# A change to a kernel

A Trainium2 kernel in Tile. Each change is traced through the code before it is run; then its result is given, and at the end why.

## The inputs

From the reference program:

~~~python
D_MODEL = 1024
BATCH = 1
SEQ = 256
DEPTH = 2
N_MIXERS = 2
N_A_LAYERS = (DEPTH + 1) // 2
N_B_LAYERS = DEPTH // 2
HGRN_EXPAND = 128
HGRN_HEADS = D_MODEL // HGRN_EXPAND
HGRN_FDIM = HGRN_HEADS * HGRN_EXPAND
HGRN_IDIM = D_MODEL // HGRN_HEADS
HGRN_CHUNK = 64
ATTN_HEADS = 8
ATTN_HEAD_DIM = D_MODEL // ATTN_HEADS
MOBA_BLOCK = 256
MOBA_TOPK = 3
MOBA_QCHUNK = 32
REL_BUCKETS = 32
REL_MAX_DISTANCE = 1024
D_FF = -(-(8 * D_MODEL) // (3 * 256)) * 256
RMS_EPS = 1e-6
kernel_name = "hgrn2_moba_interleaved_hybrid"
_drawn_inputs = setup_inputs
def setup_inputs(seed: int = 0) -> dict:
    key = jax.random.key(seed)
    ks = jax.random.split(key, 14)
    nrm = lambda k, shape, fan_in: jax.random.normal(k, shape, jnp.float32) * (fan_in ** -0.5)
    gain = lambda k, shape: 1.0 + 0.02 * jax.random.normal(k, shape, jnp.float32)
    return {
        "x": jax.random.normal(ks[0], (BATCH, SEQ, D_MODEL), jnp.float32),
        "norm_mix": gain(ks[1], (DEPTH, D_MODEL)),
        "norm_ffn": gain(ks[2], (DEPTH, D_MODEL)),
        "hgrn_w_in": nrm(ks[3], (N_A_LAYERS, D_MODEL, 2 * HGRN_FDIM + 2 * D_MODEL), D_MODEL),
        "hgrn_lb_logits": 1.0 + 0.1 * jax.random.normal(ks[4], (N_A_LAYERS + 1, HGRN_FDIM), jnp.float32),
        "hgrn_out_norm": gain(ks[5], (N_A_LAYERS, D_MODEL)),
        "hgrn_w_out": nrm(ks[6], (N_A_LAYERS, D_MODEL, D_MODEL), D_MODEL),
        "moba_w_in": nrm(ks[7], (N_B_LAYERS, D_MODEL, 3 * D_MODEL), D_MODEL),
        "moba_w_out": nrm(ks[8], (N_B_LAYERS, D_MODEL, D_MODEL), D_MODEL),
        "rel_bias_table": 0.5 * jax.random.normal(ks[9], (REL_BUCKETS, ATTN_HEADS), jnp.float32),
        "ffn_w13": nrm(ks[10], (DEPTH, D_MODEL, 2 * D_FF), D_MODEL),
        "ffn_w2": nrm(ks[11], (DEPTH, D_FF, D_MODEL), D_FF),
        "final_norm": gain(ks[12], (D_MODEL,)),
    }
def setup_inputs(seed=0):
    import zlib
    import numpy as np
    out = dict(_drawn_inputs(seed))
    spreads = {}
    factors = {'norm_mix': 3.82,
     'norm_ffn': 2.915,
     'hgrn_lb_logits': 6.041,
     'hgrn_out_norm': 4.554,
     'final_norm': 2.883}
    for name, (base, spread) in spreads.items():
        noise = np.random.default_rng([zlib.crc32(name.encode()), seed]).standard_normal(out[name].shape)
        drawn = base * np.exp(spread * noise) if base else spread * noise
        out[name] = __import__('jax').numpy.asarray(drawn.astype(out[name].dtype))
    for name, factor in factors.items():
        out[name] = (out[name] * factor).astype(out[name].dtype)
    return out
~~~

## The kernel

This version passes the check below. Parts that the changes do not touch are left out, as marked.

~~~python
from contextlib import ExitStack
import concourse.bass as bass
import concourse.tile as tile
from concourse import mybir
from concourse._compat import with_exitstack
from concourse.masks import make_identity
FT = mybir.dt.float32
FR = mybir.dt.float32r
I32 = mybir.dt.int32
U8 = mybir.dt.uint8
AF = mybir.ActivationFunctionType
OP = mybir.AluOpType
P = 128
S = 256
D = 1024
DFF = 2816
NH = 8
KT = D // P
FTN = DFF // P
EPS = 1e-6
SCALE = float(P) ** -0.5
MASKED = -1.0e30
MAGIC = 0x5F3759DF
CHUNK = 1024
# ... lines 25 to 31 stand in the diff
def quad(layer, k):
    return [("ffn_w2", layer, k + a, 512 * b, 512) for a, b in ((0, 1), (1, 0), (1, 1), (0, 0))]
def weight_plan():
    plan = []
# ... lines 36 to 42 left out
    def column(name, layer, c0, ks=range(KT)):
        for k in ks:
            plan.append((name, layer, k, c0, P))
# ... lines 46 to 55 left out
    def ffn(layer):
# ... lines 57 to 68 left out
        last = [(k, nh) for k in range(FTN - 4, FTN) for nh in range(2)]
        for k, nh in last if layer else sorted(last, key=lambda p: p[::-1]):
            plan.append(("ffn_w2", layer, k, 512 * nh, 512))
    token_major("hgrn_w_in", 2 * D)
# ... lines 73 to 79 stand in the diff
    for h in range(NH):
        column("moba_w_in", 0, P * h)
        column("moba_w_in", 0, D + P * h)
    all_rows("moba_w_out")
# ... lines 84 to 88 left out
class Buf:
    def __init__(self, ring):
        self.ring, self.tile, self.readers, self.writers, self.held = ring, None, [], [], False
    def __getitem__(self, i):
        return self.tile[i]
class Ring:
    def __init__(self, make, bufs):
        self.make, self.bufs, self.past = make, bufs, []
    def new(self, held=False):
# ... lines 98 to 103 stand in the diff
    def new(self, held=False):
        b = Buf(self)
        b.held = held
        return b
    def first(self, order):
        best = None
        for s in self.slots:
            t = None if not s[2] else 0.0 if s[1] is None else order.done(s[1])
            if t is not None and (best is None or t < best[0]):
                best = t, s
        return best
# ... lines 115 to 119 left out
class Order:
# ... lines 121 to 123 left out
    def __init__(self):
        self.clock = {"V": 0.0, "A": 0.0, "G": 0.0, "S": 0.0}
        self.now = 0.0
        self.tile = 0.0
        self.dma = 0.0
        self.wait = {"V": [], "A": [], "G": [], "S": [], "T": []}
        self.seq = 0
    def op(self, eng, cost, fn, reads=(), writes=(), alloc=(), due=0.0, nbytes=0, early=None):
        o = Op()
        o.early = self.EARLY if early is None else early
        o.after, o.lag = None, 0.0
        o.eng, o.cost, o.fn, o.alloc, o.nbytes = eng, cost, fn, tuple(alloc), nbytes
        o.due, o.end, o.seq = self.tile + due, None, self.seq
        self.seq += 1
        deps = []
        for b in reads:
            deps += b.writers
        for b in writes:
            deps += b.readers
        o.deps = [d for d in dict.fromkeys(deps)]
        for b in reads:
            b.readers.append(o)
        for b in tuple(writes) + o.alloc:
            b.writers.append(o)
        self.wait[eng].append(o)
        return o
# ... lines 150 to 222 left out
    def need(self, cond):
        for _ in range(20000):
# ... lines 225 to 235 left out
        raise RuntimeError([(o.eng, o.due, o.fn) for w in self.wait.values() for o in w][:20])
# ... lines 237 to 251 left out
    def flush(self):
        while any(self.wait.values()):
            self.pump()
            self.now += 25.0
def cv(n, fast=False):
    return ((n / 2 if fast else n) + 66) / 0.96
def ca(n, ptr=0):
    return n / 1.2 + 93 + 93 * ptr
def cg(n):
    return 150 + 2.1 * n
def ct(n):
    return 4 * max(n, P) / 2.4 + 3
MM = 109.2
@with_exitstack
def hybrid_trunk(ctx: ExitStack, tc: tile.TileContext, wts, xT, par, gfin, tab, onehot, masks, out):
    nc = tc.nc
    V, A, G, T = nc.vector, nc.scalar, nc.gpsimd, nc.tensor
    ctx.enter_context(tc.manual_schedule())
    sb = ctx.enter_context(tc.tile_pool(name="sb", bufs=1))
    ps = ctx.enter_context(tc.tile_pool(name="ps", bufs=4, space=bass.MemoryType.PSUM))
    dr = ctx.enter_context(tc.tile_pool(name="dr", bufs=1, space=bass.MemoryType.DRAM))
    od = Order()
    rings = {}
    def cut(b, off, *dims):
        t = b.tile if hasattr(b, "ring") else b
        return bass.AP(tensor=t.tensor, offset=t.offset + off, ap=[list(t.ap[0])] + [list(d) for d in dims])
    def ring(tag, shape, bufs, dt=FT):
        if tag not in rings:
            rings[tag] = Ring(lambda: sb.tile(shape, dt, name=tag, tag=tag, bufs=bufs), bufs)
        return rings[tag]
    def new(tag, shape, bufs=1, dt=FT, held=False):
        return ring(tag, shape, bufs, dt).new(held)
    def alias(tag, other, shape, dt=FT):
        o = rings[other]
        rings[tag] = Ring(lambda: sb.tile(shape, dt, name=tag, tag=other, bufs=o.bufs), o.bufs)
        rings[tag].past = o.past
    def lay_out():
        sb.tile([P, 96], FT, name="lead")
        for t in ("whi", "wlo"):
            ring(t, [P, SUB], NSUB, FR).make()
        sb.tile([P, 48], FT, name="gap")
# ... lines 293 to 301 stand in the diff
        return b
    for g in "AB":
        rings["ps" + g] = Ring(lambda g=g: ps.tile([P, 512], FT, name="ps" + g, tag=g, bufs=4), 4)
# ... lines 305 to 313 left out
    class Mark:
        def __init__(self, end):
            self.end = end
    def wrote(b):
        b.writers = [Mark(od.now)]
    plan = weight_plan()
    RAW, NSUB = 6, 6
    lay_out()
    rings["raw"] = Slots([sb.tile([P, SUB], FT, name=f"raw{i}") for i in range(RAW)])
# ... lines 323 to 334 left out
    subs, at, then = [], 0, []
# ... lines 336 to 339 left out
    for si, (_, n) in enumerate(segs):
# ... lines 341 to 372 left out
                ws["A"] = od.op("V", cv(n, True), lambda h=h, r=src, n=n: V.tensor_copy(h[:, :n], r[:, :n]), reads=[src], alloc=[h],
                      due=due - 10)
# ... lines 375 to 377 left out
            ov = od.op("V", cv(n), lambda h=h, lo=lo, r=src, o=o, n=n: V.tensor_tensor(
                lo[:, :n], r[:, o:o + n], h[:, :n].bitcast(FT), op=OP.subtract), reads=[src, h], alloc=[lo], due=due + .01)
# ... lines 380 to 392 left out
    diffs, sums, splits = {}, {}, []
# ... lines 394 to 399 left out
        od.op("V", cv(512), lambda: V.tensor_tensor(d.tile, a[:, :512], a[:, 512:], op=OP.subtract), reads=[a], alloc=[d],
              due=due - 1)
# ... lines 402 to 404 left out
        od.op("V", cv(SUB), lambda: V.tensor_tensor(halves(t.tile), halves(a.tile), cut(b, 512, (-512, 2), (1, 512)),
                                                    op=OP.add), reads=[a, b], alloc=[t],
              due=due - 8 if quads[si] == FTN - 6 else due + 1)
        if quads[si] == FTN - 6:
            od.op("V", cv(SUB), lambda: V.tensor_tensor(b.tile, a.tile, b.tile, op=OP.add), reads=[a], writes=[b],
                  due=due - 7).deps.append(loads[si + 1])
            return
        c0 = segs[si][0]
        od.op("G", 1000, lambda: nc.gpsimd.dma_start(b.tile, wts[c0 // CHUNK], accum_op=OP.add), writes=[b],
              nbytes=2 * 524288, due=due + 1)
    class Piece:
        def __init__(self, i, c, n):
            self.i, self.c, self.n = i, c, n
# ... lines 418 to 447 left out
    def mm(o, a, b, start=False, stop=False):
        T.matmul(o, a, b, start=start, stop=stop, skip_group_check=True)
    class X:
        def __init__(self, tag, k, bufs=2):
            self.h = new(f"{tag}h{k}", [P, S], bufs, FR, held=True)
            self.l = new(f"{tag}l{k}", [P, S], bufs, FR, held=True)
# ... lines 454 to 461 left out
        def free(self):
            for b in (self.h, self.l):
                b.held = False
                b.readers.append(Mark(od.now))
    def mm_w(o, w, x, start=False, stop=False):
        mm(o, w.hi, x.hi, start=start)
# ... lines 468 to 470 left out
        mm(o, w.hi, x.lo, stop=stop)
        od.main(MM, 1)
        od.pump()
    def mm_x(o, x, w, tt, start=False, stop=False, cost=2 * MM, tiles=2.0):
# ... lines 475 to 488 left out
    ones = ones128[:, 0:1]
# ... lines 490 to 494 left out
    for _ in range(8):
# ... lines 496 to 498 left out
    od.now = 1000.0
    pv = fixed("pv", [P, 8, KT])
    class Issued:
        def __init__(self, si):
            self.si = si
# ... lines 504 to 507 left out
    od.op("S", 60, lambda: A.dma_start(pv.tile, par), writes=[pv], nbytes=32768, due=-100)
# ... lines 509 to 519 left out
    bt = new("bt", [P, NH * 3 * P])
    bt.tile = bt.ring.make()
    def inside(tag, c0, n, bufs, b=bt):
        turn = [0]
        def make():
            turn[0] += 1
            c = c0 + n * ((turn[0] - 1) % bufs)
# ... lines 527 to 537 stand in the diff
    oh = fixed("oh", [33, NOH])
    tb = fixed("tb", [33, NH])
    V.memset(tb[32:33, :], MASKED)
    for z in (od.op("S", 60, lambda: nc.sync.dma_start(oh.tile, onehot), writes=[oh], nbytes=60000, due=100),
              od.op("S", 60, lambda: nc.sync.dma_start(tb[:32, :], tab), writes=[tb], nbytes=4000, due=100)):
        z.deps.append(Issued(13))
    gain = lambda i: pv[:, i, :]
    def split_x(x, k, g, due):
        hi, lo, h = x[k].h, x[k].l, hb[k]
        od.op("A", ca(S, 1), lambda: A.activation(hi.tile, hT[:, k, :], AF.Copy, scale=gain(g)[:, k:k + 1]),
              reads=[h, pv], alloc=[hi], due=due)
        od.op("V", 396, lambda: V.scalar_tensor_tensor(lo.tile, hT[:, k, :], gain(g)[:, k:k + 1], hi.tile.bitcast(FT),
                                                       op0=OP.mult, op1=OP.subtract),
              reads=[h, pv, hi], alloc=[lo], due=due + .1)
    class Stats:
        def __init__(self):
            self.acc = None
        def add(self, fn, n, bs, due):
            if self.acc is None:
                self.acc = a = new("sqacc", [P, 512], 2)
                od.op("A", ca(n), lambda: A.activation(a[:, :n], fn(), AF.Square), reads=bs, alloc=[a], due=due)
            else:
                a = self.acc
                s = new("sq", [P, 512], 2)
# ... lines 562 to 591 stand in the diff
            c = bank(g)
            def spread():
                for tt in range(2):
                    T.transpose(c[:, tt * P:tt * P + P], y[:, tt:tt + 1].to_broadcast([P, P]), ident)
            od.op("T", 220, spread, reads=[y], alloc=[c], due=due, early=700.0)
            self.row = r = new("rrow", [P, S], 2)
            od.op("A", ca(S), lambda: A.activation(r.tile, c[:, :S], AF.Copy), reads=[c], alloc=[r], due=due - 40)
# ... lines 599 to 603 left out
            od.op("V", cv(512), lambda: V.tensor_tensor(t.tile, flat(), row.tile.unsqueeze(1).to_broadcast([P, 2, S]),
                                                        op=OP.mult), reads=[b, row], alloc=[t], due=due)
            od.op("V", cv(512), lambda: V.tensor_tensor(h2, t.tile, h2, op=OP.add), reads=[t], writes=hb[2 * i:2 * i + 2], due=due)
        else:
            od.op("V", cv(512), lambda: V.tensor_tensor(h2, flat(), h2, op=OP.add), reads=[b], writes=hb[2 * i:2 * i + 2], due=due)
# ... lines 609 to 624 left out
        for kk in ks:
# ... lines 626 to 653 left out
    def feature_major(name, layer, c0, x, g):
        b = main_bank(g)
        for k in range(KT):
            mm_w(b[:, :S], piece(name, layer, k, c0, P), x[k], start=(k == 0), stop=(k == KT - 1))
        wrote(b)
        b.held = False
        return b
    st0 = Stats()
    x0 = {k: X("x", k) for k in range(KT)}
    for k in range(KT):
        split_x(x0, k, 0, 8 * k - 5)
    for i in range(4):
# ... lines 666 to 672 stand in the diff
        od.op("V", 80, lambda i=i: V.tensor_tensor(le[:, i], gain(5 + i), lbm.tile, op=OP.subtract), reads=[lbm],
              writes=[le], due=50)
    od.op("A", 110, lambda: A.activation(le.tile, le.tile, AF.Exp), reads=[le], writes=[le], due=50)
    od.op("V", 80, lambda: V.tensor_tensor(lbm.tile, le[:, 0], le[:, 1], op=OP.add), reads=[le], writes=[lbm], due=60)
    od.op("V", 120, lambda: V.reciprocal(lbm.tile, lbm.tile), reads=[lbm], writes=[lbm], due=60)
# ... lines 678 to 683 stand in the diff
        hi, lo = xs[k].h, xs[k].l
        due = 72 + 1.5 * k
        od.op("V", 396, lambda: V.scalar_tensor_tensor(f.tile, hT[:, k, :], gain(0)[:, k:k + 1], st0.row.tile,
                                                       op0=OP.mult, op1=OP.mult), reads=[st0.row, hb[k]],
              alloc=[f], due=due)
        od.op("A", ca(S), lambda: A.activation(hi.tile, f.tile, AF.Copy), reads=[f], alloc=[hi], due=due)
        od.op("V", cv(S), lambda: V.tensor_tensor(lo.tile, f.tile, hi.tile.bitcast(FT), op=OP.subtract),
              reads=[f, hi], alloc=[lo], due=due)
    for k in range(KT):
        scaled_x(k)
    ii = new("ii", [P, 2, D])
    ii.tile = ii.ring.make()
    ii.ring.past.append(ii)
    def evac_i(nh, tt, b):
        od.op("A", ca(512, 1), lambda: A.activation(ii[:, tt, 512 * nh:512 * nh + 512], b[:, :], AF.Copy,
                                                    scale=st0.col[:, tt:tt + 1]),
# ... lines 700 to 705 left out
        od.op("G", 300, lambda t=t: G.memset(t.tile, 0.0), writes=[t], due=0)
    us = {}
    sto = Stats()
    def normed(h, b, due):
        if h:
            return b, lambda: b[:, :S]
        t = new("xsf", [P, S], 3)
# ... lines 713 to 724 stand in the diff
            b = bank("A", held=True)
            r = Ring(lambda: b.tile, 1)
            user = Buf(r)
            user.readers, user.writers = b.readers, b.writers
            r.past.append(user)
            scored[i] = b, r, user
            return b
        b, r, _ = scored[i]
# ... lines 733 to 757 stand in the diff
                  reads=[f], alloc=[k2], due=7)
            for m in (1, 2, 4, 8, 16, 32):
                a, t = self.tot[m], new(f"tot{2 * m}", [P, S // (2 * m)], 2)
                self.tot[2 * m] = t
                def prod(a=a, t=t):
                    v = a.tile.rearrange("p (b z) -> p b z", z=2)
                    G.tensor_tensor(t.tile, v[:, :, 0], v[:, :, 1], op=OP.mult)
                od.op("G", cg(S // (2 * m)), prod, reads=[a], alloc=[t], due=8)
# ... lines 766 to 900 stand in the diff
                  reads=[b3], writes=[pm], due=due)
            far = pm.writers[-1]
            def s0e():
                v = b0[:, :384].rearrange("p (a y x) -> p a y x", a=2, y=3)[:, :, 0:3:2]
# ... lines 905 to 910 left out
            self.pm = pm
            if before:
                before.result()
# ... lines 914 to 965 stand in the diff
    banks = [main_bank("B") for _ in range(4)]
    for k in range(KT):
        out_rows("hgrn_w_out", 0, k, us, banks, KT, lambda i: residual(i, banks[i], x1, 2, st1, sto.row, 4 * i))
# ... lines 969 to 977 left out
    od.op("A", ca(P), lambda: A.activation(heads(tbh.tile), many, AF.Copy), reads=[tb], alloc=[tbh], due=40)
    od.op("V", cv(P), lambda: V.tensor_tensor(heads(tbl.tile), many, heads(tbh.tile.bitcast(FT)), op=OP.subtract),
          reads=[tb, tbh], alloc=[tbl], due=40)
    od.op("A", ca(NOH), lambda: A.activation(ohr.tile, oh.tile, AF.Copy), reads=[oh], alloc=[ohr], due=40)
# ... lines 982 to 989 left out
    od.op("G", 1000, lambda: G.dma_start(scr, e.tile), reads=[e], writes=[scr_b], nbytes=4 * P * NOH, due=80)
# ... lines 991 to 997 left out
    at = [si for si, (c0, _) in enumerate(segs) if c0 >= c][0] + 26
    tables = [(r, 64, 1, rows(r, 1, 64)) for r in range(0, P, 64)]
    tables += [(r, REP, j, rows(off - r, NOH - 1, REP)) for r in range(0, P, REP) for j, off in ((0, 255), (2, 511))]
    for i, (r, n, j, src) in enumerate(tables):
# ... lines 1002 to 1032 left out
        for half in range(2):
# ... lines 1034 to 1043 left out
        def __init__(self, layer, x, stats, main, places, quadrants, turns, also=None):
# ... lines 1045 to 1049 left out
            od.op("V", 80, lambda: V.tensor_scalar(self.minus.tile, stats.col.tile, -1.0, None, op0=OP.mult),
                  reads=[stats.col], alloc=[self.minus], due=20)
# ... lines 1052 to 1086 left out
                od.op("A", ca(512), lambda b=b: A.activation(g.tile, b[:, :], AF.Copy), reads=[b], alloc=[g], due=0)
# ... lines 1088 to 1240 left out
    def evac_v(nh, tt, b):
# ... lines 1242 to 1251 left out
        od.op("A", ca(512, 1), lambda: A.activation(vv[:, tt, 512 * nh:512 * nh + 512], b[:, :], AF.Copy,
                                                    scale=st2.col[:, tt:tt + 1]), reads=[b, st2.col], writes=[vv], due=4)
    token_major("moba_w_in", 2 * D, x2, "A", evac_v, 1, (("hi", "hi"), ("hi", "lo"), ("lo", "hi")))
# ... lines 1255 to 1261 stand in the diff
        od.op("V", cv(S), lambda: V.tensor_tensor(k.tile, kb[:, :S], st2.row.tile, op=OP.mult), reads=[kb, st2.row],
              alloc=[k], due=4)
        od.op("A", ca(S), lambda: A.activation(kh.tile, k.tile, AF.Copy), reads=[k], alloc=[kh], due=5)
# ... lines 1265 to 1275 left out
        def scores():
            mm(b[:, P:384], qs[:, :P], kh.tile, start=True)
            mm(b[:, P:384], qs[:, P:], kh.tile)
            mm(b[:, P:384], qs[:, :P], kl.tile)
            mm(b[:, :P], q[:, :P], k[:, :P], stop=True)
# ... lines 1281 to 1305 left out
        def values():
            w = vsplit[h]
            mm(b3[:, :S], w[:, :P], ph.tile, start=True)
            mm(b3[:, :S], w[:, P:], ph.tile)
            mm(b3[:, :S], w[:, :P], pl.tile)
            mm(b3[:, P:S], vv[:, 1, hs], pt(slice(0, P)), stop=True)
# ... lines 1312 to 1349 left out
    FIN = ((1, 0, 256), (0, 0, 512), (1, 256, 256))
    class Final:
        def __init__(self, tt):
            self.tt = tt
            self.y = new("raw", [P, SUB], RAW)
            self.g = new("raw", [P, SUB], RAW)
            self.s = new("fs", [P, 3], 2)
# ... lines 1357 to 1464 left out
~~~

## The check

Each version is built for the chip and then run in the instruction-level simulator with its race detector on. The run must end, and the outputs must be finite and agree with the reference within bounds. A version can fail by a data race, a semaphore race, a deadlock, NaN or inf, wrong values, a read of memory that it has not written, or a refusal by the build. The simulator fills memory that was never written with NaN and refuses most reads of bytes that still belong to an earlier tile. Tile gives a tile its slot at its first write; tiles of one tag take their slots in the order in which the code first writes them, while other ready work may be reordered; a deadlock over slots is found when the kernel is built.

## Change 1, to the kernel above

~~~diff
--- before.py
+++ after.py
@@ -25,7 +25,6 @@
 SUB = 1024
 FIRST = (512, 512, 512, 512)
 LEVELS = (2, 4, 8, 16)
-JOINT = {4: 20, 8: 24, 16: 32, 32: 48, 64: 0}
 EVEN = slice(56, 56 + P)
 NOH = 640
 BUCKET_STARTS = tuple(range(17)) + (21, 27, 35, 46, 59, 77, 99, 128, 166, 216)
@@ -73,7 +72,9 @@
     for h in range(NH):
         column("hgrn_w_in", 0, D + P * h)
         column("hgrn_w_in", 0, P * h)
-        column("hgrn_w_in", 0, 3 * D + P * h)
+        if h:
+            column("hgrn_w_in", 0, 3 * D + P * h - P)
+    column("hgrn_w_in", 0, 4 * D - P)
     all_rows("hgrn_w_out")
     ffn(0)
     token_major("moba_w_in", 2 * D)
@@ -98,6 +99,14 @@
         b = Buf(self)
         b.held = held
         return b
+class Past(list):
+    def __init__(self, base):
+        self.base = base
+    def __len__(self):
+        return list.__len__(self) + len(self.base)
+    def __getitem__(self, i):
+        n = list.__len__(self)
+        return list.__getitem__(self, i) if -i <= n else self.base[i + n]
 class Slots:
     def __init__(self, tiles):
         self.slots = [[t, None, True] for t in tiles]
@@ -293,9 +302,11 @@
         for k in range(KT):
             for part in "hl":
                 ring(f"x{part}{k}", [P, S], 2, FR).make()
-        for m in (1, 2, 4, 8, 16, 32, 64):
+        for m in (1, 2):
             for part in "qk":
                 ring(f"{part}{m}", [P, S], 2).make()
+        for m in (4, 8, 16, 32, 64):
+            ring(f"kq{m}", [P, 512], 2).make()
     def fixed(tag, shape, dt=FT):
         b = new(tag, shape, 1, dt)
         b.tile = b.ring.make()
@@ -527,11 +538,14 @@
             return b.tile[:, c:c + n]
         rings[tag] = Ring(make, bufs)
         return c0 + n * bufs
-    at = inside("so", 0, S, 3)
-    at = inside("xsf", at, S, 3)
-    at = inside("q128", at + 24, P, 2)
-    at = inside("k128", at + 32, P, 2)
+    inside("so", 0, S, 6)
+    at = inside("xsf", 3 * S, S, 3)
+    at = inside("cross", at + 56, P, 2)
     pm_at = at + 40
+    at = pm_at + 6 * P
+    for m in (4, 8, 16, 32, 64):
+        at = inside(f"tot{m}", at, S // m, 2)
+    small_at = at
     mk = fixed("mk", [P, NMK], U8)
     o = od.op("S", 60, lambda: nc.sync.dma_start(mk.tile, masks), writes=[mk], nbytes=NMK * P, due=65)
     o.deps.append(Issued(11))
@@ -562,30 +576,31 @@
                 od.op("A", ca(n), lambda: A.activation(s[:, :n], fn(), AF.Square), reads=bs, alloc=[s], due=due)
                 od.op("V", cv(n), lambda: V.tensor_tensor(a[:, :n], a[:, :n], s[:, :n], op=OP.add),
                       reads=[s, a], writes=[a], due=due)
-        def add_half(self, i, fn, bs, due):
-            c = slice(i % 2 * S, i % 2 * S + S)
-            if i % 2 == 0:
-                self.part = new(*(("sqacc", [P, 512], 2) if self.acc is None else ("sq", [P, 512], 2)))
-            s = self.part
-            od.op("A", ca(S), lambda: A.activation(s[:, c], fn(), AF.Square), reads=bs if i % 2 == 0 else [*bs, s],
-                  due=due, **(dict(alloc=[s]) if i % 2 == 0 else dict(writes=[s])))
-            if i % 2 and self.acc is None:
-                self.acc = s
-            elif i % 2:
-                a = self.acc
-                od.op("V", cv(512), lambda: V.tensor_tensor(a.tile, a.tile, s.tile, op=OP.add), reads=[s, a], writes=[a],
-                      due=due)
         def finish(self, g, due, pow_cost=500):
             a = self.acc
             b = bank(g)
             od.op("V", cv(S), lambda: V.tensor_tensor(a[:, :S], a[:, :S], a[:, S:], op=OP.add), reads=[a], writes=[a],
                   due=due)
+            self.sums(a, b, due)
+            self.root(b, 0, g, due, pow_cost)
+        def sums(self, a, b, due):
             def sums():
                 for tt in range(2):
                     mm(b[:, tt:tt + 1], a[:, tt * P:tt * P + P], ones, start=(tt == 0), stop=True)
             od.op("T", 430, sums, reads=[a], alloc=[b], due=due, early=700.0)
+        def root(self, b, at, g, due, pow_cost=500):
             v = new("nv", [P, 2], 2)
-            od.op("V", 80, lambda: V.tensor_scalar(v.tile, b[:, :2], 1.0 / D, EPS, op0=OP.mult, op1=OP.add),
+            src = lambda: b[:, :2]
+            if at:
+                t, src = new("sq", [P, 512], 2), lambda: t[:, :2]
+                od.op("A", ca(2 * NH), lambda b=b: A.activation(t[:, :2 * NH], b[:, at:at + 2 * NH], AF.Copy), reads=[b], alloc=[t],
+                      due=due - 40)
+                def total():
+                    for n in (NH, NH // 2, NH // 4):
+                        V.tensor_tensor(t[:, :n], t[:, :n], t[:, n:2 * n], op=OP.add)
+                od.op("V", 400, total, reads=[t], writes=[t], due=due - 40)
+                b = t
+            od.op("V", 80, lambda: V.tensor_scalar(v.tile, src(), 1.0 / D, EPS, op0=OP.mult, op1=OP.add),
                   reads=[b], alloc=[v], due=due - 40)
             self.col = y = new("ny", [P, 2], 4)
             od.op("G", pow_cost, lambda: G.tensor_tensor(y.tile, v.tile, mhalf, op=OP.pow), reads=[v], alloc=[y], due=due)
@@ -666,7 +681,11 @@
         st0.add(lambda i=i: hT[:, 2 * i:2 * i + 2, :].rearrange("p j t -> p (j t)"), 512,
                 [*hb[2 * i:2 * i + 2], x0[2 * i].h], 16 + 8 * i)
     st0.finish("A", 15)
-    lbm, le, lb, oml = (fixed(n, [P, KT]) if n != "le" else fixed(n, [P, 2, KT]) for n in ("lbm", "le", "lb", "oml"))
+    lbm, le, lb, oml = (Buf(None) for _ in range(4))
+    for i, t in enumerate((lbm, lb, oml)):
+        t.tile = bt.tile[:, small_at + KT * i:small_at + KT * i + KT]
+    le.tile = bt.tile[:, small_at + 3 * KT:small_at + 5 * KT].rearrange("p (i k) -> p i k", i=2)
+    assert small_at + 5 * KT <= NH * 3 * P, small_at
     od.op("V", 80, lambda: V.tensor_tensor(lbm.tile, gain(5), gain(6), op=OP.max),
           reads=[pv, x0[3].l], writes=[lbm], due=50)
     for i in range(2):
@@ -678,6 +697,9 @@
     od.op("V", 80, lambda: V.tensor_tensor(lb.tile, le[:, 0], lbm.tile, op=OP.mult), reads=[le, lbm], writes=[lb], due=60)
     od.op("V", 80, lambda: V.tensor_scalar(oml.tile, lb.tile, -1.0, 1.0, op0=OP.mult, op1=OP.add), reads=[lb],
           writes=[oml], due=60)
+    od.op("V", 80, lambda: V.tensor_scalar(oml.tile, oml.tile, 0.5, None, op0=OP.mult), reads=[oml], writes=[oml], due=60)
+    od.op("V", 80, lambda: V.tensor_tensor(lb.tile, lb.tile, oml.tile, op=OP.add), reads=[lb, oml], writes=[lb], due=60)
+    od.op("V", 80, lambda: V.tensor_scalar(pv[:, 4, :], pv[:, 4, :], 0.5, None, op0=OP.mult), reads=[pv], writes=[pv], due=60)
     xs = {k: X("x", k) for k in range(KT)}
     def scaled_x(k):
         f = new("xsf", [P, S], 3)
@@ -713,12 +735,15 @@
         od.op("V", cv(S), lambda: V.tensor_tensor(t.tile, b[:, :S], st0.row.tile, op=OP.mult), reads=[b, st0.row],
               alloc=[t], due=due)
         return t, lambda: t.tile
-    turn = [rings["k16"].make() for _ in range(2)]
-    def alternate():
-        turn.append(turn.pop(0))
-        return turn[1]
-    rings["k16"].make = alternate
-    zeroed = od.op("G", 1400, lambda: [G.memset(t, 0.0) for t in turn], due=0)
+    def two(ring, of=lambda t: t):
+        turn = [of(ring.make()) for _ in range(2)]
+        def alternate():
+            turn.append(turn.pop(0))
+            return turn[1]
+        ring.make = alternate
+        return turn
+    zeros = list(two(rings["q1"]))
+    zeroed = od.op("G", 1400, lambda: [G.memset(t, 0.0) for t in zeros], due=0)
     scored = {}
     def score_bank(h, i):
         if h == 0:
@@ -733,25 +758,26 @@
         u = r.new()
         scored[i] = b, r, u
         return u
+    def part(o, keys, moving, g, start=True, stop=True):
+        T.matmul(o, keys[:, 32 * g:32 * g + 32], moving, start=start, stop=stop, skip_group_check=True,
+                 tile_position=(0, 32 * g))
     class Core:
         def __init__(self, h, before):
             self.h, self.before = h, before
             self.f = new("ff", [P, S], 2)
-            self.so = new("so", [P, S], 3)
-            self.Q = {m: new(f"q{m}", [P, S], 2) for m in (4, 8, 16, 32, 64)}
-            self.even = new("q2", [P, S], 2)
-            self.k1 = new("k1", [P, S], 2)
-            self.K = {m: new(f"k{m}", [P, S], 2) for m in (2, 4, 8, 16, 32)}
-            self.K[64], self.kk = new("k128", [P, P], 2), new("k64", [P, S], 2)
+            self.so = new("so", [P, S], 6)
+            self.KQ = {m: new(f"kq{m}", [P, 512], 2) for m in (4, 8, 16, 32, 64)}
+            self.even, self.k1, self.k2 = new("q2", [P, S], 2), new("k1", [P, S], 2), new("k2", [P, S], 2)
+            self.kz, self.cross = new("q1", [P, S], 2), new("cross", [P, P], 2)
             self.tot = {1: self.f}
         def forget(self, b):
             h, f = self.h, self.f
             b, src = normed(h, b, 6)
             sg = new("sgf", [P, S], 2)
-            od.op("A", ca(S), lambda: A.activation(sg.tile, src(), AF.Sigmoid), reads=[b], alloc=[sg], due=6)
+            od.op("A", ca(S), lambda: A.activation(sg.tile, src(), AF.Tanh, scale=0.5), reads=[b], alloc=[sg], due=6)
             od.op("A", ca(S, 2), lambda: A.activation(f.tile, sg.tile, AF.Identity, scale=oml[:, h:h + 1],
                                                       bias=lb[:, h:h + 1]), reads=[sg, oml, lb], alloc=[f], due=6)
-            k1, k2 = self.k1, self.K[2]
+            k1, k2 = self.k1, self.k2
             od.op("A", ca(P), lambda: A.activation(k1[:, :P].rearrange("p (a t) -> p a t", a=2), first(f, 1), AF.Identity,
                                                    scale=-1.0, bias=1.0), reads=[f], alloc=[k1], due=7)
             od.op("A", ca(P), lambda: A.activation(second(k2, 1), second(f, 1), AF.Identity, scale=-1.0, bias=1.0),
@@ -766,135 +792,123 @@
         def query(self, b):
             f = self.f
             b, src = normed(self.h, b, 6)
-            sg = new("sgq", [P, S], 3)
-            self.mov = mov = new("mov", [P, 512], 2)
+            self.mov = mov = new("mov", [P, 512], 4)
             plain = lambda: mov[:, P:384].rearrange("p (a z t) -> p a z t", a=2, z=2)
             par = lambda t: t.rearrange("p (a t z) -> p a z t", a=2, z=2)
-            od.op("A", ca(S), lambda: A.activation(sg.tile, src(), AF.Sigmoid), reads=[b], alloc=[sg], due=6)
-            od.op("V", cv(S), lambda: V.tensor_tensor(plain(), par(src()), par(sg.tile), op=OP.mult),
-                  reads=[b, sg], alloc=[mov], due=6)
+            od.op("A", ca(S), lambda: A.activation(plain(), par(src()), AF.Silu), reads=[b], alloc=[mov], due=6)
             k1, ev = self.k1, self.even
             od.op("G", cg(P), lambda: G.tensor_tensor(
                 ev[:, EVEN].rearrange("p (a t) -> p a t", a=2), cut(mov, P, (192, 2), (1, 64)),
                 k1[:, :P].rearrange("p (a t) -> p a t", a=2), op=OP.mult), reads=[mov, k1], alloc=[ev], due=8)
             for n, m in enumerate((1, 2, 4, 8, 16, 32, 64)):
                 self.step(m, 9 + 3 * n)
-            self.scores(30)
         def gate(self, b):
             so = self.so
-            b, src = normed(self.h, b, 12)
-            od.op("A", ca(S), lambda: A.activation(so.tile, src(), AF.Sigmoid), reads=[b], alloc=[so], due=12)
+            od.op("A", ca(S), lambda: A.activation(so.tile, b[:, :S], AF.Tanh, scale=0.5), reads=[b], alloc=[so], due=12)
         def step(self, m, due):
-            Q, K, tot = self.Q, self.K, self.tot[m]
-            if m < 64:
-                k, kn = self.k1 if m == 1 else K[2], K[2]
-                n = P // m
-                bc = lambda z: cut(tot, z, (n + 1 - 2 * z, 2), (2, n // 2), (0, m))
-                if m == 1:
-                    q, pair = self.mov, self.tot[2]
-                    od.op("V", cv(P), lambda: V.tensor_tensor(
-                        cut(q, 0, (385, 2), (64, 2), (2, 32)), cut(q, P, (192, 2), (1, 2), (2, 32)),
-                        cut(tot, 0, (P + 1, 2), (2, 2), (4, 32)), op=OP.mult), reads=[q, tot], writes=[q], due=due)
-                    od.op("V", cv(P), lambda: V.tensor_tensor(
-                        cut(q, 1, (383, 2), (64, 2), (2, 32)), cut(q, 192, (64, 2), (1, 2), (2, 32)),
-                        cut(pair, 0, (64, 2), (1, 2), (2, 32)), op=OP.mult), reads=[q, pair], writes=[q], due=due)
-                    od.op("V", cv(P), lambda: V.tensor_tensor(
-                        first(kn, 1), k[:, :P].rearrange("p (a t) -> p a t", a=2), second(tot, 1), op=OP.mult),
-                        reads=[k, tot], writes=[kn], due=due).deps.append(kn.writers[0])
-                    return
-                elif m == 2:
-                    q, qn = self.mov, Q[4]
-                    of = lambda z: cut(q, 64 * z, (448 - P * z, 2), (2, 32), (1, 2))
-                else:
-                    q, qn = Q[m], Q[2 * m]
-                    of = lambda z: (first, second)[z](q, m)
-                od.op("V", cv(P), lambda: V.tensor_tensor(second(qn, m), of(1), bc(0), op=OP.mult), reads=[q, tot],
-                      alloc=[qn], due=due)
-                o = od.op("A", ca(P), lambda: A.activation(first(qn, m), of(0), AF.Copy), reads=[q], writes=[qn],
-                          due=due + .1)
-                o.deps.append(qn.writers[0])
-                kk, kn = self.kk, K[2 * m]
-                if m == 2:
-                    od.op("V", cv(P), lambda: V.tensor_tensor(first(kk, m), first(k, m), bc(1), op=OP.mult),
-                          reads=[k, tot], alloc=[kk], due=due)
-                    o = od.op("A", ca(P), lambda: A.activation(second(kk, m), second(k, m), AF.Copy), reads=[k],
-                              writes=[kk], due=due + .1)
-                    o.deps.append(kk.writers[0])
-                else:
-                    od.op("V", cv(P), lambda: V.tensor_tensor(first(kk, m), first(kk, m), bc(1), op=OP.mult),
-                          reads=[kk, tot], writes=[kk], due=due)
+            tot, k2 = self.tot[m], self.k2
+            n = P // m
+            if m == 1:
+                q, pair, k = self.mov, self.tot[2], self.k1
+                od.op("V", cv(P), lambda: V.tensor_tensor(
+                    cut(q, 0, (385, 2), (64, 2), (2, 32)), cut(q, P, (192, 2), (1, 2), (2, 32)),
+                    cut(tot, 0, (P + 1, 2), (2, 2), (4, 32)), op=OP.mult), reads=[q, tot], writes=[q], due=due)
+                od.op("V", cv(P), lambda: V.tensor_tensor(
+                    cut(q, 1, (383, 2), (64, 2), (2, 32)), cut(q, 192, (64, 2), (1, 2), (2, 32)),
+                    cut(pair, 0, (64, 2), (1, 2), (2, 32)), op=OP.mult), reads=[q, pair], writes=[q], due=due)
+                od.op("V", cv(P), lambda: V.tensor_tensor(
+                    first(k2, 1), k[:, :P].rearrange("p (a t) -> p a t", a=2), second(tot, 1), op=OP.mult),
+                    reads=[k, tot], writes=[k2], due=due).deps.append(k2.writers[0])
+            elif m == 2:
+                k, q, y, d = k2, self.mov, self.KQ[4], ((2 * m, 64 // m), (1, m))
+                o = od.op("V", cv(P), lambda: V.tensor_tensor(
+                    cut(y, 0, (384 + m, 2), *d), first(k, m), cut(tot, 1, (n - 1, 2), (2, n // 2), (0, m)), op=OP.mult),
+                    reads=[k, tot], alloc=[y], due=due)
+                od.op("V", cv(P), lambda: V.tensor_tensor(
+                    cut(y, S + m, (-P - m, 2), *d), cut(q, 64, (320, 2), (2, 32), (1, 2)),
+                    cut(tot, 0, (n + 1, 2), (2, n // 2), (0, m)), op=OP.mult), reads=[q, tot], writes=[y],
+                    due=due).after = o
+                od.op("A", ca(P), lambda: A.activation(cut(y, m, (384 - m, 2), *d), second(k, m), AF.Copy), reads=[k],
+                      writes=[y], due=due + .1).after = o
+                od.op("A", ca(P), lambda: A.activation(
+                    cut(y, S, (m - P, 2), *d), cut(q, 0, (448, 2), (2, 32), (1, 2)), AF.Copy), reads=[q], writes=[y],
+                    due=due + .1).after = o
+            elif m < 64:
+                x, y, d = self.KQ[m], self.KQ[2 * m], ((2 * m, P // m), (1, m))
+                o = od.op("V", cv(S), lambda: V.tensor_tensor(
+                    cut(y, 0, (S + m, 2), *d), cut(x, 0, (S + m, 2), *d), cut(tot, 1, (-1, 2), (2, n), (0, m)), op=OP.mult),
+                    reads=[x, tot], alloc=[y], due=due)
+                od.op("A", ca(S), lambda: A.activation(cut(y, m, (S - m, 2), *d), cut(x, m, (S - m, 2), *d), AF.Copy),
+                      reads=[x], writes=[y], due=due + .1).after = o
                 if m == 8:
-                    at = lambda t: cut(t, 0, (4 * m, 32 // m), (P + 2 * m, 2), (1, 2 * m))
-                    od.op("A", ca(P), lambda: A.activation(at(kn), at(kk), AF.Copy), reads=[kk], alloc=[kn],
-                          due=due + .2).deps.append(zeroed)
-                    return
-                od.op("A", ca(P), lambda: A.activation(
-                    joint(kn, 2 * m).rearrange("p (b z i) -> p b z i", z=2, i=2 * m),
-                    cut(kk, 0, (4 * m, 32 // m), (P + 2 * m, 2), (1, 2 * m)), AF.Copy), reads=[kk], alloc=[kn], due=due + .2)
-                return
-            self.q128 = q = new("q128", [P, P], 2)
-            Q, k = Q[64], self.kk
-            def last():
-                A.activation(q[:, :64], Q[:, P:192], AF.Copy, scale=tot[:, 3:4])
-                A.activation(q[:, 64:], Q[:, 192:], AF.Copy)
-                A.activation(k[:, :64], k[:, :64], AF.Copy, scale=tot[:, 1:2])
-            od.op("A", 3 * ca(64) + 186, last, reads=[Q, k, tot], writes=[k], alloc=[q], due=due)
+                    kz, e = self.kz, (1, 16)
+                    od.op("A", ca(P), lambda: A.activation(cut(kz, 0, (32, 4), (P + 16, 2), e), cut(y, 0, (32, 4), (400, 2), e),
+                                                           AF.Copy), reads=[y], alloc=[kz], due=due + .2).deps.append(zeroed)
+            else:
+                x, c = self.KQ[64], self.cross
+                od.op("V", cv(P), lambda: V.tensor_tensor(
+                    c.tile.rearrange("p (a t) -> p a t", a=2), cut(x, 0, (P, 2), (1, 64)), cut(tot, 1, (2, 2), (0, 64)),
+                    op=OP.mult), reads=[x, tot], alloc=[c], due=due)
         def scores(self, due):
-            h, Q, K, mov = self.h, self.Q, self.K, self.mov
+            h, KQ, k2, mov = self.h, self.KQ, self.k2, self.mov
             pm = pms[h % 2]
             moff = {2: 2 * P, 4: 3 * P, 8: 4 * P}
             def take(m, src):
                 d = ((2 * m, 64 // m), (1, m))
                 V.copy_predicated(cut(pm, m, (S - m, 2), *d), cut(mk, moff[m], (64, 2), (m, 64 // m), (1, m)), src)
-            def part(o, keys, moving, g, n):
-                T.matmul(o, keys[:, n * g:n * g + n], moving, start=True, stop=True, skip_group_check=True,
-                         tile_position=(0, n * g))
             def level(b, c, m):
-                keys = joint(K[m], m)
+                x = KQ[m]
                 for g in range(4):
-                    z, j, p = g % 2, g // 2, b[32 * g:32 * g + 32, :]
-                    if m == 32:
-                        at, to = m + 96 * z + 64 * j, 2 * P * z + 64 * j + m * (1 - z)
-                        part(p[:, to:to + m], keys, Q[m][:, at:at + m], g, m)
-                    elif m == 16:
+                    p, k = b[32 * g:32 * g + 32, :], 32 * g
+                    z, j = (g % 2, g // 2) if m == 32 else (g // 2, 0)
+                    if m == 16:
                         for z in range(2):
-                            at, to = m + 32 * g + (P - m) * z, 2 * P * z + 32 * g + m * (1 - z)
-                            part(p[:, to:to + m], K[m][:, P * z:P * z + P], Q[m][:, at:at + m], g, 32)
+                            at = 32 * g + m * (1 - z)
+                            part(p[:, 2 * P * z + at:2 * P * z + at + m], self.kz[:, P * z:P * z + P],
+                                 x[:, S - P * z + at:S - P * z + at + m], g)
+                    elif m > 16:
+                        at = 64 * j + m * (1 - z)
+                        part(p[:, 2 * P * z + at:2 * P * z + at + m], x[:, 384 * z:384 * z + P],
+                             x[:, S - P * z + at:S - P * z + at + m], g)
                     else:
-                        part(cut(p, c + 16 * g, (64, 2), (m, 16 // m), (1, m)), keys,
-                             cut(Q[m], m + 32 * g, (P - m, 2), (2 * m, 16 // m), (1, m)), g, 32)
+                        for z in range(2):
+                            part(cut(p, c + 64 * z + 16 * g, (m, 16 // m), (1, m)), x[:, 384 * z:384 * z + P],
+                                 cut(x, S - P * z + k + m * (1 - z), (2 * m, 16 // m), (1, m)), g)
             b0, b, b3 = (score_bank(h, i) for i in range(3))
-            ev, keys, before = self.even, K[64], self.before
+            self.sums, ev, before = b, self.even, self.before
+            earlier = before and before.before
             def products():
                 for a, (c, to) in enumerate(((64, 64), (S, 192))):
                     for g in range(4):
-                        part(cut(b0[32 * g:32 * g + 32, :], to + 16 * g, (64, 2), (1, 16)), K[2][:, a * P:a * P + P],
-                             cut(mov, c + 16 * g, (P, 2), (1, 16)), g, 32)
+                        part(cut(b0[32 * g:32 * g + 32, :], to + 16 * g, (64, 2), (1, 16)), k2[:, a * P:a * P + P],
+                             cut(mov, c + 16 * g, (P, 2), (1, 16)), g)
                 for g in range(4):
                     part(cut(b0[32 * g:32 * g + 32, :], 16 * g, (320, 2), (1, 16)), ones128,
-                         cut(ev, EVEN.start + 16 * g, (64, 2), (1, 16)), g, 32)
+                         cut(ev, EVEN.start + 16 * g, (64, 2), (1, 16)), g)
                 for i, m in enumerate((4, 8)):
                     level(b, P * i, m)
-                for m in (16, 32):
+                for m in (16, 32, 64):
                     level(b3, 0, m)
-                for z in range(2):
-                    to = 2 * P * z + 64 * (1 - z)
-                    part(b3[64 * z:64 * z + 64, to:to + 64], keys, Q[64][:, 64 + 64 * z:P + 64 * z], z, 64)
-                mm(b3[:, P:2 * P], self.kk[:, :P], self.q128.tile, start=True, stop=True)
+                for g in range(4):
+                    keys = self.cross if g < 2 else KQ[64]
+                    part(b3[32 * g:32 * g + 32, P:192], keys, self.cross[:, 64:], g)
+                    part(b3[32 * g:32 * g + 32, 192:S], keys, KQ[64][:, 192:S], g)
+                if earlier:
+                    earlier.squares(b)
                 if before:
                     before.values()
-            reads = [ev, mov, self.kk, self.q128, *K.values(), *Q.values()]
+            reads = [ev, mov, k2, self.kz, self.cross, *KQ.values()]
             kw = dict(reads=reads, alloc=[b0, b, b3]) if h else dict(reads=reads, writes=[b0, b, b3])
             if before:
                 before.b4 = score_bank(h - 1, 3)
-                kw["reads"] += [ii, before.pm]
+                kw["reads"] += [ii, before.pm] + ([earlier.sq] if earlier else [])
                 kw["alloc"].append(before.b4)
             if h == 0:
                 for t in (b0, b, b3):
                     od.op("A", ca(384), lambda t=t: A.activation(t[:, :3 * P], pm.tile.rearrange("p a t -> p (a t)"), AF.Copy),
                           reads=[pm], alloc=[t], due=due - 25)
-            o = od.op("T", 1600, products, due=due, early=2800.0, **kw)
-            o.lag = 1200.0
+            o = od.op("T", 1600, products, due=due, early=2800.0 if h < 4 else 1500.0, **kw)
+            o.lag = 1200.0 if h < 4 else 600.0
             if h == 0:
                 o.deps += b0.writers[:1] + b.writers[:1] + b3.writers[:1]
             od.op("A", ca(3 * P), lambda: A.activation(pm.tile.rearrange("p a t -> p (a t)"), b3[:, :3 * P], AF.Copy),
@@ -914,52 +928,86 @@
         def values(self):
             pm, b4 = self.pm, self.b4
             hs = slice(self.h * P, self.h * P + P)
-            mm(b4[:, :S], ii[:, 0, hs], pm[:, 0:2, :].rearrange("p a t -> p (a t)"), start=True)
-            mm(b4[:, P:S], ii[:, 1, hs], pm[:, 2, :], stop=True)
+            for g in range(4):
+                part(b4[32 * g:32 * g + 32, :S], ii[:, 0, hs], pm[:, 0:2, :].rearrange("p a t -> p (a t)"), g, stop=False)
+            for g in range(4):
+                part(b4[32 * g:32 * g + 32, P:S], ii[:, 1, hs], pm[:, 2, :], g, start=False)
+        def squares(self, b):
+            for tt in range(2):
+                for g in range(4):
+                    c = 384 + 2 * self.h + tt
+                    part(b[32 * g:32 * g + 32, c:c + 1], self.sq[:, P * tt:P * tt + P], ones, g)
         def finish(self):
-            self.b4 = score_bank(self.h, 3)
-            od.op("T", ct(S) + ct(P), self.values, reads=[ii, self.pm], alloc=[self.b4], due=0)
+            self.b4, b, last = score_bank(self.h, 3), self.sums, self.before
+            def values():
+                self.values()
+                last.squares(b)
+            od.op("T", 700, values, reads=[ii, self.pm, last.sq], writes=[b], alloc=[self.b4], due=0,
+                  early=700.0)
             self.result()
+            od.op("T", 300, lambda: self.squares(b), reads=[self.sq], writes=[b], due=0)
         def result(self):
             h, so, b4 = self.h, self.so, self.b4
-            due = 30
+            due = 14
             us[h] = X("x", h)
             hi, lo = us[h].h, us[h].l
             u = new("u", [P, S], 3)
-            od.op("V", 396, lambda: V.scalar_tensor_tensor(u.tile, b4[:, :S], gain(4)[:, h:h + 1], so.tile, op0=OP.mult,
-                                                           op1=OP.mult), reads=[b4, so], alloc=[u], due=due)
-            sto.add_half(h, lambda: b4[:, :S], [b4], due)
-            od.op("A", ca(S), lambda: A.activation(hi.tile, u.tile, AF.Copy), reads=[u], alloc=[hi], due=due)
-            od.op("V", cv(S), lambda: V.tensor_tensor(lo.tile, u.tile, hi.tile.bitcast(FT), op=OP.subtract),
-                  reads=[u, hi], alloc=[lo], due=due)
+            od.op("V", 396, lambda: V.scalar_tensor_tensor(u.tile, so.tile, 1.0, b4[:, :S], op0=OP.add, op1=OP.mult), reads=[b4, so], alloc=[u], due=due)
+            self.sq = sq = new("sq", [P, 512], 2)
+            od.op("A", ca(S), lambda: A.activation(sq[:, :S], b4[:, :S], AF.Square), reads=[b4], alloc=[sq], due=due)
+            g = gain(4)[:, h:h + 1]
+            od.op("A", ca(S, 1), lambda: A.activation(hi.tile, u.tile, AF.Copy, scale=g), reads=[u, pv], alloc=[hi], due=due)
+            od.op("V", cv(S), lambda: V.scalar_tensor_tensor(lo.tile, u.tile, g, hi.tile.bitcast(FT), op0=OP.mult,
+                                                             op1=OP.subtract), reads=[u, hi], alloc=[lo], due=due)
     for i, (tag, n, pad) in enumerate((("sgf", S, 16), ("ff", S, 48), ("mov", 512, 56))):
         sb.tile([P, pad], FT, name=f"gap{i}")
         ring(tag, [P, n], 2).make()
+    r, turn = rings["mov"], []
+    r.bufs = 4
+    def four(make=r.make):
+        turn.append(len(turn) % 4)
+        return make() if turn[-1] < 2 else sb.tile([P, 512], FT, name="yt", tag="yt", bufs=2)
+    r.make = four
     first = lambda b, m: cut(b, 0, (P + m, 2), (2 * m, 64 // m), *[(1, m)][:m - 1])
-    joint = lambda b, m: b[:, JOINT[m]:JOINT[m] + P]
     second = lambda b, m: cut(b, m, (P - m, 2), (2 * m, 64 // m), *[(1, m)][:m - 1])
     c = None
     for h in range(NH):
-        c = Core(h, c)
+        last, c = c, Core(h, c)
         xx = xs if h else x0
         c.forget(feature_major("hgrn_w_in", 0, D + P * h, xx, "B"))
         c.query(feature_major("hgrn_w_in", 0, P * h, xx, "B"))
-        c.gate(feature_major("hgrn_w_in", 0, 3 * D + P * h, xx, "B"))
+        if last:
+            last.gate(feature_major("hgrn_w_in", 0, 3 * D + P * (h - 1), xs, "B"))
+        c.scores(22 if h else 30)
         if h == 0:
             for k in range(KT):
                 x0[k].free()
+    c.gate(feature_major("hgrn_w_in", 0, 3 * D + P * (NH - 1), xs, "B"))
     c.finish()
+    for k in range(KT):
+        xs[k].free()
+    sto.root(c.sums, 384, "A", 40)
     for b, _, u in scored.values():
         b.readers += u.readers + u.writers
         b.held = False
-    for k in range(KT):
-        xs[k].free()
-    sto.finish("A", 40)
+    rings["mov"].bufs = 2
     ring("yt", [P, 2, S], 2)
     for n, m in enumerate((1, 2, 4, 8, 16, 32, 64)):
-        alias(f"hh{n}", f"q{m}", [P, S], FR)
-        alias(f"hl{n}", f"k{m}", [P, S], FR)
+        if m < 4:
+            alias(f"hh{n}", f"q{m}", [P, S], FR)
+            alias(f"hl{n}", f"k{m}", [P, S], FR)
+            continue
+        pair = []
+        def half(i, pair=pair, m=m, turn=None):
+            if not pair:
+                pair += [sb.tile([P, 512], FR, name=f"kq{m}", tag=f"kq{m}", bufs=2) for _ in range(2)]
+            turn.append(turn.pop(0))
+            return pair[turn[0]][:, S * i:S * i + S]
+        for i, hl in enumerate("hl"):
+            rings[f"h{hl}{n}"] = r = Ring(lambda i=i, half=half, turn=[0, 1]: half(i, turn=turn), 2)
+            r.past = Past(rings[f"kq{m}"].past)
     alias("lg", "mov", [P, 512])
+    alias("kf", "ff", [P, S])
     alias("pt", "sq", [P, 512])
     x1 = {k: X("x", k) for k in range(KT)}
     st1 = Stats()
@@ -1255,7 +1303,7 @@
     ao = {}
     def attend(h, qb, kb):
         hs = slice(h * P, h * P + P)
-        q, k = new("sgf", [P, S], 2), new("ff", [P, S], 2)
+        q, k = new("sgf", [P, S], 2), new("kf", [P, S], 2)
         kh, kl, qs, ph, pl = (rings[f"hl{i}"].new() for i in range(1, 6))
         od.op("V", 396, lambda: V.scalar_tensor_tensor(q.tile, qb[:, :S], SCALE, st2.row.tile, op0=OP.mult, op1=OP.mult),
               reads=[qb, st2.row], alloc=[q], due=2)
~~~

### Trace

1. Hunks in the diff's order.
   - `JOINT` goes.
   - The weight plan delays each gate column by one head.
   - `Past` is a list chained to a base.
   - `lay_out`: tags q4..q64 and k4..k64 become `kq{m}` of 512.
   - `inside`: `so` has 6 slots, `xsf` sits at 3*S, `cross`, `pm_at` and `tot4..64` move.
   - `Stats`: `sums` and `root` are split out, `add_half` goes.
   - `lbm/le/lb/oml` move into `bt`, halvings of `oml` and `pv[:,4]` are added, and the halved `oml` is added to `lb`.
   - The zeroed pair moves from k16 to q1.
   - `Core` is rewritten: tanh gates, Silu, joint K/Q steps, column-tiled products, squares in bank `b` from column 384.
   - `mov` gets 4 slots, two of them from tag yt.
   - From m=4 on, aliases hh/hl are halves of kq tiles; `kf` aliases ff.

2. Plan against consumption. The plan gives, for h=0, D and 0; for h=1, D+128, 128, 3D; for h=7, D+896, 896, 3D+768; then 4D-128 = 3D+896. The loop calls `forget`, `query`, then `last.gate` at `3 * D + P * (h - 1)`, and at the end 3D+128*7. The two orders agree.

3. `bt` space. `so` covers 0..1536 and `xsf` 768..1536. `cross` starts at 1592 and ends at 1848; `pm_at`=1888; the masks take 768, to 2656. The tots take 2*(64+32+16+8+4)=248, to 2904. The small area ends at 2944, under 3072, so the assert holds.

4. Does `so` in slots 3..5 destroy live `xsf` data? `xsf` is used by `scaled_x` and by `normed` for h=0 only. `gate(3)` needs matmuls over `xs`, which were made from `xsf`, and comes heads after head 0's query. Both are slices of the one tile `bt`, so Tile orders the overlap. It closes there.

5. Gate algebra. f = lb + oml*sigmoid(x). The new lines give oml' = (1-lb)/2, lb' = lb+oml', and f = oml'*tanh(x/2)+lb', which is the same. The lb update lists reads `[lb, oml]`, so it follows the halving. Output: `u=(so+1)*b4` times a gain halved in `pv[:, 4, :]`, again the same; `hi` and `lo` use the same g, and the `hi` op reads `pv`. Gain rows 5 and 6 are untouched.

6. Gate for h=0. It no longer calls `normed`, but now multiplies with `xs`, which already carries `st0.row`. Normalisation is applied once.

7. Layout of `KQ[m]`, 512 wide: keys of half 0 at 0..127, queries of half 1 at 128..255, queries of half 0 at 256..383, keys of half 1 at 384..511. Step m=2 (n=64):
   - keys go to 0 and 386 with tot 1+2j and 64+2j;
   - queries go to 258 and 128 with tot 2j and 65+2j;
   - the copies go to 2 and 384, then 256 and 130.

   Each start has period 4 and width 2, so all 512 columns are written. The factors match the removed `bc(1)` and `bc(0)`.

8. Step m=4 (n=32): `cut(y, 0, (S + m, 2), *d)` covers 0+8j and 260+8j, j<32, four wide, so 256 columns of scaled blocks. The tot index is 1+2j, then 2j, at most 63 of 64. The copy starts at 4 and 256 and covers the rest. For half 1, j=16 gives keys at 388 with tot[32], the old n+0; and queries at 128 with tot[33], the old n+1. Step m=32 uses tot indices up to 7 of 8. All operands have three free dims.

9. `kz`. The copy writes 32b and 144+32b, 16 wide, from y at 32b and 400+32b. Products read kz[:, 0:128] and [128:256], so the other 16 of each 32 must be zero. `zeros` holds both q1 tiles; `zeroed` memsets them, and the first copies name it in `deps`. `alternate` returns A, B, A. Later heads rewrite the same columns, so the zeros survive.

10. Products. m=16: query 256-128z+at, output 256z+at, as removed. m=32: g=2j+z; g=3 gives keys 384+96, the odd block of half 1. m=64: g=0,1 use keys 0..63 with queries 320..383; g=2,3 use keys 448..511 with queries 128..191. Cross: `c` holds key columns 0..63 times tot[1] and queries 128..191 times tot[3]; g<2 takes `cross`, g>=2 takes KQ[64] 64..127, with queries `cross[:, 64:]` and KQ[64] 192..255. The old product is rebuilt. Levels 4 and 8 now give native rows for each z, the rows the old joint order also gave, and `take` still masks.

11. Accumulation. Does `start=True` in `values` wipe another quadrant's partial sum? Per the Trainium skill's PSUM page, such a start clears bits only in the bank and quadrants written. Each g is one quadrant, and the second pass with start=False hits columns 128..255 whose bits its own first pass set. `squares` writes columns 384..399 of `b`; later starts there clear bits and not data, and the levels write columns 0..255 only.

12. Who writes all squares? `products(h)` calls `earlier.squares` for h-2, so heads 0..5 come by h=7; `finish` adds head 6 and then head 7. `root` reads 384..399 and depends on `b.writers`. The folds 8, 4, 2 over index 2h+tt end in columns 0 and 1. `sq` has two slots: sq(h) is read in products(h+2), ahead of sq(h+2)'s write at head h+2's result, called in scores(h+3). No column lacks a writer.

13. Banks. `sto.root` calls `bank("A")` while four A banks are still `held`; does this block for ever? The op is only queued: `op` appends to `wait` and does not pump, and `b.held = False` follows directly. The body of `bank` is left out, but it already serves `score_bank` with a plain `held` flag. The release also adds `u.readers`, which by then include `root`'s read.

14. Reuse. `mov`: turns 0,1 take tag mov and 2,3 tag yt; h=6,7 end in yt. Ring `yt` starts with an empty past, but its users follow the residual banks, which need every head's result, hence after products(7). `lg` waits on past[-2], no earlier than its true predecessor. In `half`, hh and hl both get pair[1] and then pair[0], in disjoint halves; `Past` returns base[-2] and then base[-1]. No second tile of `kq` waits on this pair, so no slot cycle forms.

15. `b4` order: `result` for h is called in scores(h+1), after `last.gate`, so `so` has its writer. At the end `gate(7)` precedes `finish`. The `u` op has one PSUM input, which VectorE allows. Silu and Tanh are ScalarE functions; the Trainium skill does not say how closely Silu is fitted.

16. Space: ten tags of 2 KiB become five of 4 KiB; the small fixed tags go. It shrinks.

17. Weighing. No fault followed from a step. The riskiest new access is the 16 square columns kept in a score bank through eight heads of starts, closed by starts clearing bits only. The remaining doubt lies in unseen ring code (`past` indexing, `after`). The forecast is that the version passes.

Verdict before the run: it passes the check (chance of passing: 77 in 100).

### Result

The version passed the check.

## Why change 1 passed

A near version read memory that it had not written, or went out of bounds:

~~~text
RuntimeError: Attempt to read data for sbuf tensor sq_2342 (id: 288) accessed memory that's potentially conflicting with
  - sq_257 (line 289, id: 54)
~~~

From that version to this one:

~~~diff
--- before.py
+++ after.py
@@ -594,5 +594,5 @@
             if at:
                 t, src = new("sq", [P, 512], 2), lambda: t[:, :2]
-                od.op("A", ca(2 * NH), lambda: A.activation(t[:, :2 * NH], b[:, at:at + 2 * NH], AF.Copy), reads=[b], alloc=[t],
+                od.op("A", ca(2 * NH), lambda b=b: A.activation(t[:, :2 * NH], b[:, at:at + 2 * NH], AF.Copy), reads=[b], alloc=[t],
                       due=due - 40)
                 def total():
~~~

In the new `root`, the line that decides between the two versions is the evacuation of the square sums. `od.op` stores the function and turns its `reads` list into `deps`. `reads=[b]` is evaluated at once and names the score bank, but the lambda's body runs only when the scheduler issues the op. A few lines later `root` executes `b = t`. A Python closure looks a name up when it is called, so a plain `lambda:` would find `b` equal to `t`. `lambda b=b:` binds the PSUM bank at definition. `t` then receives columns 384..399 of that bank, and `total` folds 16 columns to two.

The near version differs only in lacking `b=b`. There the activation would read `t[:, 384:400]` while making the first write to `t`. The message reports a read of `sq_2342` whose bytes are potentially still those of `sq_257`, an earlier tile of tag `sq`. It does not name the instruction; the diff does, since the activation's line is the only one changed. The dependency list that `od.op` builds was the same in both versions; the address was wrong.

The rule on late lookup comes from the code and Python; the rule on another tile's bytes comes from the check and the message. `src = ... t[:, :2]` is safe, since `t` is not rebound.

The trace in hindsight. The verdict was right, but the risk nearest to failure was not examined. Step 12 says "`root` reads 384..399 and depends on `b.writers`". That holds for this version, yet the dependency list is the same in the near version, which fails; the step never quotes `lambda b=b` or `b = t`. The recounts hold: 2944 of 3072 columns in `bt`, 16 square columns, folds of 8, 4 and 2. Step 13 rests on the left-out body of `bank`, and step 14 on the left-out indexing of `past` and the release of slots. The pass settles both doubts for the build and simulator; a chip was not run.

To carry over. When a function handed to a deferred scheduler uses a local name, check whether that name is rebound later in the same function, and whether a default argument fixes its value; a correct `reads` list does not show which tile the function will address.
